# A change to a kernel

A Trainium2 kernel in Tile for eight cores. Each change is traced through the code before it is run; then its result is given, and at the end why.

## The reference

~~~python
import jax, jax.numpy as jnp
from jax import lax
import numpy as np
D_MODEL = 1024
BATCH = 1
SEQ = 1024
DEPTH = 1
D_PLE = 256
RWKV_WIDTH = D_MODEL // 2
HEAD_SIZE = 64
N_HEADS = RWKV_WIDTH // HEAD_SIZE
POOL_WIDTH = D_MODEL - RWKV_WIDTH
POOL_WINDOWS = (2, 4, 8, 16)
N_POOL_GROUPS = len(POOL_WINDOWS)
POOL_GROUP = POOL_WIDTH // N_POOL_GROUPS
DECAY_LORA = 64
AAA_LORA = 64
GATE_LORA = 128
RWKV_SPLITS = (RWKV_WIDTH, 2 * RWKV_WIDTH, 3 * RWKV_WIDTH, 3 * RWKV_WIDTH + DECAY_LORA, 3 * RWKV_WIDTH + DECAY_LORA + AAA_LORA)
RWKV_IN = 3 * RWKV_WIDTH + DECAY_LORA + AAA_LORA + GATE_LORA
IN_WIDTH = RWKV_IN + POOL_WIDTH
D_FF = -(-8 * D_MODEL // (3 * 256)) * 256
ALPHA = (2.0 * DEPTH) ** 0.25
BETA = (8.0 * DEPTH) ** -0.25
LN_EPS = 1e-5
GN_EPS = 1e-5 * HEAD_SIZE
kernel_name = 'hybrid_rwkv7_pool_deepnorm'
def layer_norm(x, g, b, eps=LN_EPS):
    xf = x.astype(jnp.float32)
    mu = jnp.mean(xf, axis=-1, keepdims=True)
    var = jnp.mean(jnp.square(xf - mu), axis=-1, keepdims=True)
    return ((xf - mu) * lax.rsqrt(var + eps) * g + b).astype(x.dtype)
def token_shift(z):
    return jnp.pad(z, ((0, 0), (1, 0), (0, 0)))[:, :-1]
def wkv7(r, w, k, v, a, b):
    B_, T_, H_, N_ = r.shape
    def step(S, inp):
        r_t, w_t, k_t, v_t, a_t, b_t = inp
        Sa = jnp.einsum('bhvk,bhk->bhv', S, a_t)
        S = S * w_t[:, :, None, :] + Sa[..., None] * b_t[:, :, None, :] + v_t[..., None] * k_t[:, :, None, :]
        y = jnp.einsum('bhvk,bhk->bhv', S, r_t)
        return S, y
    xs = tuple(jnp.moveaxis(t, 1, 0) for t in (r, w, k, v, a, b))
    S0 = jnp.zeros((B_, H_, N_, N_), jnp.float32)
    _, ys = lax.scan(step, S0, xs)
    return jnp.moveaxis(ys, 0, 1)
def rwkv7_time_mix(z, mu, w0, wl_up, a0, al_up, gl_up, k_k, k_a, r_k, lnx_g, lnx_b):
    B_, T_, _ = z.shape
    f32 = jnp.float32
    zs = z + (token_shift(z) - z) * mu
    r, k, v, wd, ad, gd = jnp.split(zs, RWKV_SPLITS, axis=-1)
    w_log = -jax.nn.softplus(-(w0 + jnp.tanh(wd) @ wl_up)) - 0.5
    decay = jnp.exp(-jnp.exp(w_log.astype(f32)))
    a = jax.nn.sigmoid(a0 + ad @ al_up)
    g = jax.nn.sigmoid(gd) @ gl_up
    def heads(t):
        return t.astype(f32).reshape(B_, T_, N_HEADS, HEAD_SIZE)
    kk = heads(k * k_k)
    kk = kk / jnp.maximum(jnp.sqrt(jnp.sum(kk * kk, axis=-1, keepdims=True)), 1e-12)
    k2 = k * (1.0 + (a - 1.0) * k_a)
    rh, kh, vh, ah = heads(r), heads(k2), heads(v), heads(a)
    y = wkv7(rh, heads(decay), kh, vh, -kk, kk * ah)
    m = jnp.mean(y, axis=-1, keepdims=True)
    var = jnp.mean(jnp.square(y - m), axis=-1, keepdims=True)
    y = (y - m) * lax.rsqrt(var + GN_EPS) * lnx_g.reshape(N_HEADS, HEAD_SIZE) + lnx_b.reshape(N_HEADS, HEAD_SIZE)
    y = y + jnp.sum(rh * kh * r_k, axis=-1, keepdims=True) * vh
    y = y.reshape(B_, T_, RWKV_WIDTH) * g.astype(f32)
    return y.astype(z.dtype)
def multiscale_pool(u, pool_w, pool_scale):
    B_, T_, _ = u.shape
    f32 = jnp.float32
    uf = u.astype(f32).reshape(B_, T_, N_POOL_GROUPS, POOL_GROUP)
    c = jnp.cumsum(uf, axis=1)
    pos = jnp.arange(1, T_ + 1, dtype=f32)
    outs = []
    for j, W in enumerate(POOL_WINDOWS):
        cj = c[:, :, j]
        c_prev = jnp.pad(cj, ((0, 0), (W, 0), (0, 0)))[:, :T_]
        cnt = jnp.minimum(pos, float(W))
        outs.append((cj - c_prev) / cnt[None, :, None] - uf[:, :, j])
    d = jnp.stack(outs, axis=2)
    y = jnp.einsum('btgc,gcd->btgd', d, pool_w.astype(f32)).reshape(B_, T_, POOL_WIDTH)
    return (y * pool_scale.astype(f32)).astype(u.dtype)
def setup_float32(seed: int = 0) -> dict:
    key = jax.random.key(0)
    ks = jax.random.split(key, 32)
    f32 = jnp.float32
    L, D = DEPTH, D_MODEL
    def nrm(k, shape, scale):
        return jax.random.normal(k, shape, f32) * scale
    lin = jnp.linspace(0.0, 1.0, RWKV_WIDTH, dtype=f32)
    return {
        'x': nrm(ks[0], (BATCH, SEQ, D), 1.0),
        'p': nrm(ks[1], (L, BATCH, SEQ, D_PLE), 1.0),
        'ln_in_g': 1.0 + nrm(ks[2], (D,), 0.02),
        'ln_in_b': nrm(ks[3], (D,), 0.02),
        'w_in': nrm(ks[4], (L, D, IN_WIDTH), D ** -0.5),
        'mu_shift': jax.random.uniform(ks[5], (L, RWKV_IN), f32),
        'w0': (-6.0 + 5.0 * lin ** 0.85)[None, :] + nrm(ks[6], (L, RWKV_WIDTH), 0.1),
        'wl_up': nrm(ks[7], (L, DECAY_LORA, RWKV_WIDTH), 0.1 * DECAY_LORA ** -0.5),
        'a0': nrm(ks[8], (L, RWKV_WIDTH), 0.1),
        'al_up': nrm(ks[9], (L, AAA_LORA, RWKV_WIDTH), 0.1 * AAA_LORA ** -0.5),
        'gl_up': nrm(ks[10], (L, GATE_LORA, RWKV_WIDTH), GATE_LORA ** -0.5),
        'k_k': 0.85 + nrm(ks[11], (L, RWKV_WIDTH), 0.05),
        'k_a': 1.0 + nrm(ks[12], (L, RWKV_WIDTH), 0.05),
        'r_k': nrm(ks[13], (L, N_HEADS, HEAD_SIZE), 0.1),
        'lnx_g': 1.0 + nrm(ks[14], (L, RWKV_WIDTH), 0.02),
        'lnx_b': nrm(ks[15], (L, RWKV_WIDTH), 0.02),
        'pool_w': nrm(ks[16], (L, N_POOL_GROUPS, POOL_GROUP, POOL_GROUP), POOL_GROUP ** -0.5),
        'pool_scale': 1.0 + nrm(ks[17], (L, POOL_WIDTH), 0.1),
        'w_out': nrm(ks[18], (L, D, D), BETA * D ** -0.5),
        'ln1_g': 1.0 + nrm(ks[19], (L, D), 0.02),
        'ln1_b': nrm(ks[20], (L, D), 0.02),
        'ffn_gate': nrm(ks[21], (L, D, D_FF), D ** -0.5),
        'ffn_up': nrm(ks[22], (L, D, D_FF), D ** -0.5),
        'ffn_down': nrm(ks[23], (L, D_FF, D), BETA * D_FF ** -0.5),
        'pl_proj': nrm(ks[24], (L, D_PLE, D), BETA * D_PLE ** -0.5),
        'pl_gate': nrm(ks[25], (L, D, D), D ** -0.5),
        'ln2_g': 1.0 + nrm(ks[26], (L, D), 0.02),
        'ln2_b': nrm(ks[27], (L, D), 0.02),
    }
def reference_float32(x, p, ln_in_g, ln_in_b, w_in, mu_shift, w0, wl_up, a0, al_up, gl_up, k_k, k_a, r_k,
              lnx_g, lnx_b, pool_w, pool_scale, w_out, ln1_g, ln1_b, ffn_gate, ffn_up, ffn_down,
              pl_proj, pl_gate, ln2_g, ln2_b):
    h = layer_norm(x, ln_in_g, ln_in_b)
    for i in range(DEPTH):
        z = h @ w_in[i]
        z_rwkv, u = z[..., :RWKV_IN], z[..., RWKV_IN:]
        y_a = rwkv7_time_mix(z_rwkv, mu_shift[i], w0[i], wl_up[i], a0[i], al_up[i], gl_up[i],
                             k_k[i], k_a[i], r_k[i], lnx_g[i], lnx_b[i])
        y_b = multiscale_pool(u, pool_w[i], pool_scale[i])
        mix = jnp.concatenate([y_a, y_b], axis=-1) @ w_out[i]
        h = layer_norm(ALPHA * h + mix, ln1_g[i], ln1_b[i])
        f = (jax.nn.silu(h @ ffn_gate[i]) * (h @ ffn_up[i])) @ ffn_down[i]
        e = jax.nn.sigmoid(h @ pl_gate[i]) * (p[i] @ pl_proj[i])
        h = layer_norm(ALPHA * h + f + e, ln2_g[i], ln2_b[i])
    return h
_drawn_inputs = setup_float32
def setup_float32(seed=0):
    import zlib
    import numpy as np
    out = dict(_drawn_inputs(seed))
    spreads = {}
    factors = {'ln_in_b': 2.889,
     'wl_up': 8.0,
     'a0': 7.12,
     'al_up': 7.602,
     'k_k': 8.0,
     'k_a': 6.015,
     'lnx_g': 22.424,
     'lnx_b': 22.735,
     'ln1_g': 2.8,
     'ln1_b': 2.901,
     'ln2_g': 7.852,
     'ln2_b': 8.736,
     'pool_scale': 2.856}
    for name, (base, spread) in spreads.items():
        noise = np.random.default_rng([zlib.crc32(name.encode()), seed]).standard_normal(out[name].shape)
        drawn = base * np.exp(spread * noise) if base else spread * noise
        out[name] = __import__('jax').numpy.asarray(drawn.astype(out[name].dtype))
    for name, factor in factors.items():
        out[name] = (out[name] * factor).astype(out[name].dtype)
    return out
def setup_inputs():
    return {k: jnp.asarray(v).astype(jnp.bfloat16) for k, v in setup_float32(0).items()}
def reference(**inputs):
    out = reference_float32(**{k: v.astype(jnp.float32) for k, v in inputs.items()})
    return jax.tree.map(lambda v: v.astype(jnp.bfloat16), out)
~~~

## The kernel

This version passes the check below. Parts that the changes do not touch are left out, as marked.

~~~python
import ml_dtypes
import numpy as np
import concourse.bass as bass
from concourse import mybir
from concourse.kernels.custom_comms.mesh import tile_mesh_alltoall_device
from concourse.libnrt import PhysicalAddress, get_dma_mask_from_physical, logical_to_physical_core_id
from contextlib import ExitStack
AF = mybir.ActivationFunctionType
OP = mybir.AluOpType
BF = mybir.dt.bfloat16
F32 = mybir.dt.float32
ALL = ("core_a", "core_b", "hbm")
GROUPS = [list(range(8))]
CDEC = float(np.exp(-0.5))
ALPHA = float(2.0 ** 0.25)
LN_EPS = 1e-5
GN_EPS = 1e-5 * 64
NFF = 22
LEVELS = (2, 4, 8, 16, 32)
WIDE = ("ident", "rst", "up_s", "up_i", "cen", "ones")
HALF = ("id64", "us64", "u1", "l2", "l4", "l8", "l16", "l32")
KO = (0, 4, 1, 5, 2, 6, 3, 7)
# ... lines 23 to 43 left out
    def upper(b):
        return ((s // (2 * b)) == (t // (2 * b))) & ((t // b) % 2 == 1) & ((s // b) % 2 == 0)
# ... lines 46 to 71 left out
def kernel(tc, ins, outs):
    nc = tc.nc
    out = outs[0]
    V, A, G, PE, SP = nc.vector, nc.scalar, nc.gpsimd, nc.tensor, nc.sync
# ... lines 76 to 79 left out
    NT = tab.shape[1]
# ... lines 81 to 84 left out
    def cm(h, j):
        return (j // 2) * 4 + h * 2 + (j % 2)
    with ExitStack() as top:
# ... lines 88 to 92 left out
        masks = cp.tile([128, NT], BF, name="masks")
        wz = cp.tile([128, 512], BF, name="wz")
        V.memset(wz[:], 0.5)
        def warm(n, t):
            for _ in range(n):
                PE.matmul(t, lhsT=wz[:, 0:128], rhs=wz[:, 0:t.shape[-1]], start=True, stop=True)
        def mk(n):
            if n in WIDE:
                o = WIDE.index(n) * 128
                return masks[:, o:o + 128]
            o = len(WIDE) * 128 + HALF.index(n) * 64
            return masks[:, o:o + 64]
        ident = mk("ident")
        A.preload_act_table_set("natural_log_exp_and_others")
        xo = f1.tile([128, 1024], BF, name="xo")
        SP.dma_start(out=xo[:, 0:512], in_=ins["x"][0, :, 0:512])
        A.dma_start(out=xo[:, 512:1024], in_=ins["x"][0, :, 512:1024])
        vrA = f1.tile([18, 128], BF, name="vrA")
        A.dma_start(out=vrA[0:8, :], in_=ins["ln_in_g"].rearrange("(k p) -> k p", p=128))
        SP.dma_start(out=vrA[8:16, :], in_=ins["ln_in_b"].rearrange("(k p) -> k p", p=128))
        G.dma_start(out=masks[:, 0:256], in_=tab_d[:, 0:256])
        G.dma_start(out=masks[:, 256:NT], in_=tab_d[:, 256:NT])
        A.dma_start(out=vrA[16:18, :], in_=ins["mu_shift"][0, 1536:1792].rearrange("(j c) -> j c", j=2))
        wsl = f1.tile([128, 8, 448], BF, name="wsl")
# ... lines 117 to 121 left out
        mub = f1.tile([128, 1, 64], BF, name="mub")
        for i_, o_ in ((0, 512),):
            SP.dma_start(out=mub[:, i_, :], in_=ins["mu_shift"][0:1, bass.ds(pid * 64 + o_, 64)].to_broadcast([128, 64]))
        wsh = f1.tile([128, 1, 8, 64], BF, name="wsh")
        vrB = f1.tile([10, 128], BF, name="vrB")
        vrC = fa.tile([20, 128], BF, name="vrC")
        def dup(r, n):
            return vrB[r:r + n, :].rearrange("j (h c) -> j h c", h=2)
        wal = cp.tile([128, 64], BF, name="wal")
        G.dma_start(out=wal[0:64, :], in_=ins["wl_up"][0])
        G.dma_start(out=wal[64:128, :], in_=ins["al_up"][0])
        for r, nm in ((2, "w0"), (3, "a0"), (4, "k_k")):
            G.dma_start(out=dup(r, 1), in_=ins[nm][0:1, :].unsqueeze(1).to_broadcast([1, 2, 64]))
        G.dma_start(out=dup(5, 1), in_=ins["k_a"][0:1, :].unsqueeze(1).to_broadcast([1, 2, 64]))
        G.dma_start(out=dup(6, 1), in_=ins["r_k"][0, 0:1, :].unsqueeze(1).to_broadcast([1, 2, 64]))
# ... lines 137 to 142 left out
        glt = cp.tile([128, 64], BF, name="glt")
        lgx = cp.tile([128, 64], BF, name="lgx")
        lbx = cp.tile([128, 64], BF, name="lbx")
        bandt = cp.tile([128, 4, 128], BF, name="bandt")
        edget = cp.tile([128, 2, 4, 16], BF, name="edget")
        vecA = cp.tile([128, 18], F32, name="vecA")
        derl = cp.tile([128, 2], F32, name="derl")
        vec = cp.tile([128, 30], F32, name="vec")
        der = cp.tile([128, 16], F32, name="der")
        ybT = cp.tile([128, 4, 128], BF, name="ybT")
        ycat = cp.tile([128, 8, 64], BF, name="ycat")
        ysend = cp.tile([128, 8, 64], BF, name="ysend")
        pin = cp.tile([128, 256], BF, name="pin")
        plp = cp.tile([128, 2, 1024], BF, name="plp")
        hTo = cp.tile([128, 8, 130], BF, name="hTo")
        G.memset(hTo[:, :, 0:2], 0.0)
        hTa = cp.tile([128, 8, 128], BF, name="hTa")
        zs = cp.tile([128, 3, 2, 256], BF, name="zs")
        lgg = cp.tile([128, 8, 64], BF, name="lgg")
        bvg = cp.tile([128, 8, 64], BF, name="bvg")
        epsg = cp.tile([128, 1], F32, name="epsg")
        V.memset(epsg[:], GN_EPS)
        epsl = cp.tile([128, 1], F32, name="epsl")
        V.memset(epsl[:], LN_EPS)
        ln15 = cp.tile([128, 1], F32, name="ln15")
        V.memset(ln15[:], 15.0 * float(np.log(2.0)))
        rst = fa.tile([128, 4, 128], BF, name="rst")
        G.tensor_copy(out=rst[:], in_=mk("rst").unsqueeze(1).to_broadcast([128, 4, 128]))
        def ln_stats(halves, pool, tagp):
            st = pool.tile([128, 2, 6], F32, name=tagp + "st")
            mv = pool.tile([128, 2], F32, name=tagp + "mv")
            rs = pool.tile([128, 1], F32, name=tagp + "rs")
            nb = pool.tile([128, 1], F32, name=tagp + "nb")
            for q in range(2):
                V.bn_stats(out=st[:, q, :], in_=halves[q])
            V.bn_aggr(out=mv[:], in_=st[:])
            A.activation(rs[:], mv[:, 1:2], AF.Ln, bias=epsl[:])
            A.activation(rs[:], rs[:], AF.Exp, scale=-0.5)
            V.scalar_tensor_tensor(out=nb[:], in0=mv[:, 0:1], scalar=-1.0, in1=rs[:], op0=OP.mult, op1=OP.mult)
            return rs, nb
# ... lines 183 to 197 left out
        hTe = [f1.tile([128, 8, 4, 130], BF, name="hTe%d" % i) for i in range(2)]
        lsend = f1.tile([128, 2, 130], BF, name="lsend")
        lg = fa.tile([128, 8, 2, 130], BF, name="lg")
        pm = top.enter_context(tc.psum_pool(name="pm", bufs=1))
        def bank(shape, dt=F32, nm="b"):
            return pm.tile(shape, dt, name=nm, tag="ps", bufs=6)
        def bank2(shape, dt=F32, nm="c"):
            return pm.tile(shape, dt, name=nm, tag="psq", bufs=2)
        UN = {"k": (256, 8), "r": (320, 7), "v": (384, 9)}
        zp = {n: bank([128, 2, 256], F32, "z" + n) for n in UN}
        ACTE, PEE, DVEE = mybir.EngineType.Activation, mybir.EngineType.PE, mybir.EngineType.DVE
        zwarm = zp["v"][:].rearrange("p a b -> p (a b)")
        with tc.manual_schedule(engines={ACTE, PEE, DVEE}):
# ... lines 211 to 215 left out
            xh = f1.tile([128, 1024], BF, name="xh")
# ... lines 217 to 225 left out
            t1l = f1.tile([128, 2, 128], F32, name="t1l")
# ... lines 227 to 237 left out
            def vrows(r_, n_, o_):
                vps = bank2([128, 32], BF, "vps2")
                PE.transpose(vps[:, 0:n_], r_[:], ident[0:n_, 0:n_])
                V.tensor_copy(out=vec[:, o_:o_ + n_], in_=vps[:, 0:n_])
# ... lines 242 to 248 left out
        PLE = mybir.EngineType.Pool
        order = ExitStack()
        order.enter_context(tc.manual_schedule(engines={PLE}))
        wu = wp.tile([128, 8, 512], BF, name="wu", offset=16384 + 67584)
# ... lines 253 to 263 left out
        wout = wp.tile([128, 8, 1024], BF, name="wout", offset=0)
        gate = [wp.tile([128, 8, 1408], BF, name="gate%d" % i, offset=16384 + i * 22528) for i in range(2)]
        up = [wp.tile([128, 8, 1408], BF, name="up0", offset=16384 + 45056)]
        seed = hTe[1][0:1, 0, 0, 2:3]
        hTl = cp.tile([128, 8, 32], BF, name="hTl")
        G.tensor_copy(out=wout[0:1, 0, 0:1], in_=seed)
        G.tensor_copy(out=gate[0][0:1, 0, :].rearrange("p (q c) -> p q c", q=2)[:, :, 0], in_=hTe[1][0:1, 0, 0, 2:4])
        G.tensor_copy(out=up[0][0:1, 0, :].rearrange("p (q c) -> p q c", q=2)[:, :, 0], in_=hTe[1][0:1, 0, 0, 2:4])
        poolw = cp.tile([128, 4, 128], BF, name="poolw")
        G.tensor_copy(out=poolw[0:1, 0, 0:1], in_=seed)
        G.tensor_copy(out=glt[0:1, 0:1], in_=seed)
        G.tensor_copy(out=lgx[0:1, 0:1], in_=seed)
        G.tensor_copy(out=lbx[0:1, 0:1], in_=seed)
        G.tensor_copy(out=bandt[0:1, 0, 0:1], in_=seed)
        G.tensor_copy(out=edget[0:1, 0, 0, 0:1], in_=seed)
        G.tensor_copy(out=pin[0:1, 0:1], in_=seed)
        G.tensor_copy(out=plp[0:1, 0, 0:1], in_=seed)
        G.tensor_copy(out=gate[1][0:1, 0, 0:1], in_=seed)
        SP.dma_start(out=wu[:], in_=winv[:, :, 1792:2304])
        def halo(piece):
            V.tensor_copy(out=hTe[piece][:, 1:8, :, 1], in_=hTe[piece][:, 0:7, :, 129])
        def zmm(n, piece, which=(0, 1), ks=range(4)):
            col = UN[n][0]
            taps = 2 if n == "k" else 1
            for tap in which[:taps]:
                for k in ks:
                    kk_ = piece * 4 + k
                    lt = wsl[:, kk_, col:col + 64] if tap == 0 else wsh[:, 0, kk_, :]
                    for q in range(2):
                        for h in range(2):
                            c0 = q * 4 + h * 2
                            PE.matmul(zp[n][64 * h:64 * h + 64, q, :], lhsT=lt, rhs=hTe[piece][:, c0:c0 + 2, k, 2 - tap:130 - tap], start=(piece == 0 and tap == 0 and k == 0 and q == 0), stop=(piece == 1 and tap == taps - 1 and k == 3 and q == 1))
        E32 = ("thw", "cs", "nrm", "csm")
        def ta(shape, dt, nm):
            if nm in ("sq", "rn", "rk"):
                return fa.tile(shape, dt, name=nm, tag="e16", bufs=2)
            if nm in E32:
                return fa.tile(shape, dt, name=nm, tag="e32", bufs=4)
            return fa.tile(shape, dt, name=nm)
# ... lines 303 to 330 left out
        def c4(t):
            return t[:].rearrange("p (a b) -> p a b", a=4)
        t1s = {}
        t2s = {}
        def shift_a(n):
            vi = UN[n][1]
            ps = zp[n]
            t1s[n] = t1 = fa.tile([128, 2, 256], F32, name="t1", tag="t1", bufs=1)
            t2s[n] = t_ = fa.tile([128, 2, 256], BF, name="t2", tag="t2", bufs=1)
            G.memset(t_[0:64, 0, 0:1], 0.0)
            A.activation(t1[:], ps[:], AF.Identity, scale=der[:, vi:vi + 1])
        def shift_b(n):
            vi = UN[n][1]
            ps, t_ = zp[n], t2s[n]
            A.activation(t_[:, :, 1:256], ps[:, :, 0:255], AF.Identity, scale=vec[:, vi:vi + 1])
            A.activation(t_[64:128, :, 0], ps[0:64, :, 255], AF.Identity, scale=vec[0:64, vi:vi + 1])
            A.activation(t_[0:64, 1, 0:1], ps[64:128, 0, 255:256], AF.Identity, scale=vec[64:128, vi:vi + 1])
        def shift_g(n):
            u = list(UN).index(n)
            G.tensor_tensor(out=zs[:, u], in0=t1s[n][:], in1=t2s[n][:], op=OP.add)
        R2 = (slice(0, 64), slice(64, 128))
        def half(n, k):
            return mk(n).unsqueeze(1).to_broadcast([128, k, 64])
        LTd = ta([128, 8, 64], BF, "LTd")
        LTo = ta([64, 8, 64], BF, "LTo")
        U = fa.tile([128, 8, 64], BF, name="U", tag="U", bufs=2)
        M = fa.tile([128, 8, 64], BF, name="M", tag="M", bufs=2)
        bks = {}
        def bscores(jp):
            bks[jp] = bk = [bank([128, 2, 128]) for _ in range(2)]
            for m in range(2):
                for h in range(2):
                    j = jp * 2 + m
                    hs = R2[h]
                    PE.matmul(bk[h][0:64, m, 0:128], lhsT=bn[hs, j, 0:64], rhs=aq[hs, j, 0, :], start=True, stop=True)
                    PE.matmul(bk[h][64:128, m, 0:64], lhsT=bn[hs, j, 64:128], rhs=aq[hs, j, 0, 64:128], start=True, stop=True)
        def bevac(jp):
            gs = slice(jp * 4, jp * 4 + 4)
            for h in range(2):
                c0 = cm(h, jp * 2)
                V.tensor_tensor(out=LTd[:, c0:c0 + 2, :], in0=bks[jp][h][:, :, 0:64], in1=half("us64", 2), op=OP.mult)
            V.tensor_tensor(out=LTd[:, gs, :], in0=LTd[:, gs, :], in1=half("id64", 4), op=OP.add)
            V.tensor_tensor(out=U[:, gs, :], in0=LTd[:, gs, :], in1=half("u1", 4), op=OP.mult)
            ps = bank2([128, 4, 64])
            for i in range(4):
                for r in R2:
                    PE.matmul(ps[r, i, :], lhsT=U[r, jp * 4 + i, :], rhs=mk("id64")[r, :], start=True, stop=True)
            A.copy(M[:, gs, :], ps[:])
        uT = cp.tile([128, 2, 512], BF, name="uT")
        ups = {}
        def umm(ks):
            if 0 in ks:
                ups[0] = bank2([128, 512], F32, "ups")
            for k in ks:
                PE.matmul(ups[0][:], lhsT=hTo[:, k, 2:130], rhs=wu[:, k, :], start=(k == 0), stop=(k == 7))
        def uhalo():
            ups[1] = bank([128, 512], F32, "uph")
            for a in range(2):
                for j in range(4):
                    PE.matmul(ups[1][32 * j:32 * j + 32, :], lhsT=hTl[:, 2 * j + a, :], rhs=wu[:, 2 * j + a, :], start=(a == 0), stop=(a == 1), tile_position=(0, 32 * j))
        with tc.manual_schedule(engines={ACTE, PEE, DVEE}):
# ... lines 392 to 420 left out
                V.tensor_copy(out=e64[:].rearrange("p (q h m) -> p q h m", q=2, h=2)[:, :, h, :], in_=csm[64 * h:64 * h + 64, :, 127:128].rearrange("p (q m) o -> p q (m o)", q=2))
            V.tensor_tensor(out=e64[:], in0=e64[:], in1=mid64[:, 1:9], op=OP.add)
            kz = zp["k"][:].rearrange("p a b -> p (a b)")
            A.activation(kk[:], kz, AF.Identity, scale=vec[:, 4:5])
            V.tensor_tensor(out=sq[:], in0=kk[:], in1=kk[:], op=OP.mult)
            V.tensor_tensor(out=k2[:], in0=k2[:], in1=kz, op=OP.mult)
            psn = bank2([128, 512], F32, "psn")
            PE.matmul(psn[:], lhsT=mk("ones"), rhs=sq[:], start=True, stop=True)
            zmm("v", 0, ks=(2, 3))
            zmm("v", 1)
            for i in range(2):
                G.tensor_copy(out=hTl[:, i * 4:i * 4 + 4, :], in_=hTe[i][:, bass.ds(prev, 1), :, 98:130].rearrange("p r k t -> p (r k) t"))
            G.tensor_scalar(out=sgd[:], in0=sgd[:], scalar1=0.5, scalar2=0.5, op0=OP.mult, op1=OP.add)
            A.activation(eqx[:, :, 0], cs[:, :, 63], AF.Exp, scale=CDEC)
            A.activation(ek[:], csm[:], AF.Exp, scale=CDEC)
            A.activation(eqx[:, :, 1:129], csm[:], AF.Exp, scale=-CDEC)
            shift_a("r")
            QS = (slice(0, 256), slice(256, 512))
            for qs in QS:
                V.tensor_scalar(out=nrm[:, qs], in0=psn[:, qs], scalar1=1e-24, scalar2=None, op0=OP.max)
            for qs in QS:
                A.activation(nrm[:, qs], nrm[:, qs], AF.Ln, scale=float(2.0 ** 30))
                A.activation(rn[:, qs], nrm[:, qs], AF.Exp, bias=ln15[:], scale=-0.5)
            V.tensor_tensor(out=c4(ane), in0=c4(ane), in1=ek[:], op=OP.mult)
            for q in range(2):
                qs = QS[q]
                js = slice(q * 2, q * 2 + 2)
                V.tensor_tensor(out=kkn[:, qs], in0=kk[:, qs], in1=rn[:, qs], op=OP.mult)
                V.tensor_tensor(out=aq[:, js, 0, :], in0=c4(kkn)[:, js], in1=eqx[:, js, 0:128], op=OP.mult)
                V.tensor_tensor(out=bn[:, js], in0=c4(kkn)[:, js], in1=c4(ane)[:, js], op=OP.mult)
            A.activation(f64[:], e64[:], AF.Exp, scale=-CDEC)
            bscores(0)
            umm(range(2))
            bscores(1)
            for h in range(2):
                A.copy(ff[64 * h:64 * h + 64, :].rearrange("p (q m) -> p q m", q=2), f64[:].rearrange("p (q h m) -> p q h m", q=2, h=2)[:, :, h, :])
            umm(range(2, 4))
            shift_b("r")
            bevac(0)
            umm(range(4, 6))
            bevac(1)
            for jp in range(2):
                for h in range(2):
                    c0 = cm(h, jp * 2)
                    A.copy(LTo[:, c0:c0 + 2, :], bks[jp][h][0:64, :, 64:128])
        shift_g("r")
        G.tensor_tensor(out=aq[:, :, 1, :], in0=rz.rearrange("p (a b) -> p a b", a=4), in1=eqx[:, :, 1:129], op=OP.mult)
        G.tensor_tensor(out=kt[:], in0=c4(k2), in1=ek[:], op=OP.mult)
        bc = {}
        def bc_load(nm, pool, **kw):
            t = pool.tile([128, 1024], BF, name="bc_" + nm, **kw)
            if nm.startswith("ln1"):
                G.tensor_copy(out=t[0:1, 0:1], in_=ycat[0:1, 0, 0:1])
            SP.dma_start(out=t[:], in_=ins[nm][0].unsqueeze(0).to_broadcast([128, 1024]))
            bc[nm] = t
        gv = ins["ffn_gate"][0].rearrange("(k p) c -> p k c", p=128)
        uv = ins["ffn_up"][0].rearrange("(k p) c -> p k c", p=128)
        def w_load(wt, src, q):
            SP.dma_start(out=wt[q // 2][:, :, (q % 2) * 704:(q % 2) * 704 + 704], in_=src[:, :, q * 704:q * 704 + 704])
        def w_part(wt, src, lo, hi, k0=0, k1=8):
            SP.dma_start(out=wt[1][:, k0:k1, lo:hi], in_=src[:, k0:k1, 1408 + lo:1408 + hi])
        SP.dma_start(out=poolw[:], in_=ins["pool_w"][0].rearrange("g c d -> c g d"))
        SP.dma_start(out=wout[:], in_=ins["w_out"][0].rearrange("(k p) c -> p k c", p=128))
        SP.dma_start(out=glt[:], in_=ins["gl_up"][0])
        SP.dma_start(out=lgx[:], in_=ins["lnx_g"][0:1, :].to_broadcast([128, 64]))
        SP.dma_start(out=lbx[:], in_=ins["lnx_b"][0:1, :].to_broadcast([128, 64]))
        SP.dma_start(out=bandt[:].rearrange("p g t -> p (g t)"), in_=band_d[:, :])
        SP.dma_start(out=edget[:].rearrange("p a g t -> p (a g t)"), in_=edge_d[bass.ds(pid * 128, 128), :])
        w_load(gate, gv, 0)
        w_load(up, uv, 0)
        w_load(gate, gv, 1)
        w_load(up, uv, 1)
        SP.dma_start(out=pin[:], in_=ins["p"][0, 0])
        SP.dma_start(out=plp[:], in_=ins["pl_proj"][0].rearrange("(k p) c -> p k c", p=128))
        w_part(gate, gv, 0, 256, 0, 2)
        f1s.close()
        f2 = fbs.enter_context(tc.sbuf_pool(name="frontb", bufs=1, reuse_waits="tile"))
        def t2(shape, dt, nm):
            return f2.tile(shape, dt, name=nm)
        QbT = t2([128, 8, 128], BF, "QbT")
        AkT = t2([128, 8, 128], BF, "AkT")
        QkT = t2([128, 8, 128], BF, "QkT")
        U6 = t2([128, 8, 128], BF, "U6")
        vtok = t2([128, 8, 64], BF, "vtok")
        vcen = t2([128, 8, 64], BF, "vcen")
        ktok = t2([128, 8, 64], BF, "ktok")
        btok = t2([128, 8, 64], BF, "btok")
        ga = t2([128, 8, 2, 64], BF, "ga")
        gtok = t2([128, 8, 64], BF, "gtok")
        bon = t2([128, 8], F32, "bon")
        PT = t2([128, 8, 64], BF, "PT")
        QhT = t2([128, 8, 128], BF, "QhT")
        ones = t2([128, 1], BF, "ones")
        kh = ta([128, 4, 128], BF, "kh")
        bh = ta([128, 4, 128], BF, "bh")
        up_s = mk("up_s").unsqueeze(1)
        up_i = mk("up_i").unsqueeze(1)
        G.memset(U6[64:128, :, 0:64], 0.0)
        G.memset(ones[:], 1.0)
        dF = fa.tile([64, 8, 64], F32, name="dF", tag="e32", bufs=4)
        G.tensor_tensor(out=dF[:], in0=ident[0:64, 0:64].unsqueeze(1).to_broadcast([64, 8, 64]), in1=f64[:].unsqueeze(2).to_broadcast([64, 8, 64]), op=OP.mult)
        def level(M, U, b, f1_, f2_, f3_, fpe):
            last = b == 32
            X = fa.tile([128, 8, 64], BF, name="X", tag="X", bufs=2)
            M2 = fa.tile([128, 8, 64], BF, name="M2", tag="M", bufs=2)
            U2 = U6 if last else fa.tile([128, 8, 64], BF, name="U2", tag="U", bufs=2)
            for g in range(2):
                gs = slice(g * 4, g * 4 + 4)
                ps = bank([128, 4, 64])
                for i in range(4):
                    for r in R2:
                        PE.matmul(ps[r, i, :], lhsT=LTd[r, g * 4 + i, :], rhs=M[r, g * 4 + i, :], start=True, stop=True)
                V.tensor_tensor(out=X[:, gs, :], in0=ps[:], in1=half("l%d" % b, 4), op=OP.mult)
            fpe()
            f1_()
            for g in range(2):
                gs = slice(g * 4, g * 4 + 4)
                ps = bank([128, 4, 64])
                for i in range(4):
                    for r in R2[:1] if last else R2:
                        PE.matmul(ps[r, i, :], lhsT=U[r, g * 4 + i, :], rhs=X[r, g * 4 + i, :], start=True, stop=True)
                if last:
                    A.copy(M2[0:64, gs, :], ps[0:64])
                else:
                    A.copy(M2[:, gs, :], ps[:])
                ps = bank([128, 4, 64])
                for i in range(4):
                    for r in R2:
                        PE.matmul(ps[r, i, :], lhsT=X[r, g * 4 + i, :], rhs=U[r, g * 4 + i, :], start=True, stop=True)
                cpy = (lambda o, i: V.tensor_copy(out=o, in_=i)) if g == 0 else A.copy
                if last:
                    for r in R2:
                        cpy(U2[r, gs, r], ps[r])
                else:
                    cpy(U2[:, gs, :], ps[:])
                if g == 0:
                    f2_()
            f3_()
            return M2, U2
        def none():
            pass
        kb = {}
        def kscores(jp, h):
            kb[jp, h] = bk = bank2([128, 2, 256])
            for m in range(2):
                j = jp * 2 + m
                PE.matmul(bk[:, m, :], lhsT=kt[R2[h], j, :], rhs=aq[R2[h], j, :, :].rearrange("p a b -> p (a b)"), start=True, stop=True)
        def amask(jp, h):
            c0 = cm(h, jp * 2)
            V.tensor_tensor(out=AkT[:, c0:c0 + 2, :], in0=kb[jp, h][:, :, 0:128], in1=up_s.to_broadcast([128, 2, 128]), op=OP.mult)
        def qmask(jp, h):
            c0 = cm(h, jp * 2)
            A.copy(QkT[:, c0:c0 + 2, :], kb[jp, h][:, :, 128:256])
            G.tensor_tensor(out=QkT[:, c0:c0 + 2, :], in0=QkT[:, c0:c0 + 2, :], in1=up_i.to_broadcast([128, 2, 128]), op=OP.mult)
        qb = {}
        def qscores(jp, h):
            qb[jp, h] = bk = bank2([128, 2, 128])
            for m in range(2):
                j = jp * 2 + m
                PE.matmul(bk[:, m, :], lhsT=bn[R2[h], j, :], rhs=aq[R2[h], j, 1, :], start=True, stop=True)
        def bmask(jp, h):
            c0 = cm(h, jp * 2)
            V.tensor_tensor(out=QbT[:, c0:c0 + 2, :], in0=qb[jp, h][:], in1=up_i.to_broadcast([128, 2, 128]), op=OP.mult)
# ... lines 584 to 590 left out
            def evac(q, cpy=A.copy):
                cpy(dst[:, q * 4:q * 4 + 4, :].rearrange("p (h m) c -> p m h c", h=2), ps[:, 2 * q:2 * q + 2, :].rearrange("p m (h c) -> p m h c", h=2))
# ... lines 593 to 597 left out
        def gatep():
            psg = bank([128, 8, 64])
            for c in range(8):
                PE.matmul(psg[:, c, :], lhsT=sgd[:, c, :], rhs=glt[:], start=True, stop=True)
            A.copy(gtok[:], psg[:])
        def bonus():
            for h in range(2):
                psb = bank([128, 8])
                for j in range(4):
                    c = cm(h, j)
                    PE.matmul(psb[:, c:c + 1], lhsT=rk[R2[h], j * 128:(j + 1) * 128], rhs=ones[R2[h], :], start=True, stop=True)
                A.copy(bon[:].rearrange("p (q h m) -> p q h m", q=2, h=2)[:, :, h], psb[:].rearrange("p (q h m) -> p q h m", q=2, h=2)[:, :, h])
# ... lines 610 to 612 left out
        if True:
            def vshift():
                shift_b("v")
                shift_g("v")
            M, U = level(M, U, 2, none, none, lambda: (umm(range(6, 8)), shift_a("v"), A.copy(uT[:, 0, :], ups[0][:]), V.scalar_tensor_tensor(out=rk[:], in0=rz, scalar=vec[:, 6:7], in1=k2[:], op0=OP.mult, op1=OP.mult)), lambda: (vrows(vrC, 20, 10), totok(aq[:, :, 0, :], ga[:, :, 1, :])))
# ... lines 618 to 620 left out
            M, U = level(M, U, 4, lambda: V.tensor_copy(out=uT[:, 1, :], in_=ups[1][:]), lambda: amask(0, 0), lambda: (qmask(0, 0), vshift()), lambda: (uhalo(), kscores(0, 0)))
# ... lines 622 to 625 left out
            M, U = level(M, U, 8, lambda: bmask(0, 0), lambda: amask(0, 1), lambda: (qmask(0, 1), gatep()), lambda: (kscores(0, 1), qscores(0, 0)))
            M, U = level(M, U, 16, lambda: bmask(0, 1), lambda: amask(1, 0), lambda: (qmask(1, 0), totok(vz4, vcen[:], True)), lambda: (kscores(1, 0), qscores(0, 1)))
            M, U = level(M, U, 32, lambda: bmask(1, 0), none, none, lambda: (kscores(1, 1), qscores(1, 0)))
            G.tensor_tensor(out=lgg[:], in0=gtok[:], in1=lgx[:].unsqueeze(1).to_broadcast([128, 8, 64]), op=OP.mult)
            dT = t2([128, 4, 128], BF, "dT")
            def pool_band():
                psd = bank([128, 4, 128], F32, "psd")
                for g in range(4):
                    PE.matmul(psd[:, g, :], lhsT=uT[:, 0, g * 128:g * 128 + 128], rhs=bandt[:, g, :], start=(g == 0), stop=False)
                for g in range(4):
                    PE.matmul(psd[:, g, 0:16], lhsT=uT[:, 1, g * 128:g * 128 + 128], rhs=edget[:, 1, g, :], start=False, stop=(g == 3))
                return psd
            cols = ((0, 512), (512, 768), (768, 1024))
            def hmix(n):
                lo, hi = cols[n]
                mix.append((bank if n < 2 else bank2)([128, hi - lo], F32, "mixp"))
                for k in range(lo // 128, hi // 128):
                    PE.matmul(mix[n][:, k * 128 - lo:k * 128 - lo + 128], lhsT=hTa[:, k, :], rhs=ident, start=(k * 128 == lo), stop=False)
            mix = []
            X = fa.tile([128, 8, 64], BF, name="X6", tag="X", bufs=2)
# ... lines 646 to 691 left out
            def pmap(g):
                gs = slice(max(g * 4, 1), g * 4 + 4)
                psp = bank([64, 4, 64])
                for c in range(gs.start, gs.stop):
                    PE.matmul(psp[:, c - g * 4, :], lhsT=ua[:, c, 1, :], rhs=btok[:, c, :], start=True, stop=True)
                V.tensor_tensor(out=PT[0:64, gs], in0=psp[:, gs.start - g * 4:4], in1=dF[:, gs], op=OP.add)
            def qhat(cs_):
                ps = bank([64, 4, 128], F32, "qh")
                for i, c in enumerate(cs_):
                    h, j = (c % 4) // 2, (c // 4) * 2 + c % 2
                    PE.matmul(ps[:, i, :], lhsT=ua[:, c, 1, :], rhs=QbT[:, c, :], start=True, stop=False)
                    PE.matmul(ps[:, i, :], lhsT=ident[:, R2[h]], rhs=aq[:, j, 1, :], start=False, stop=True)
                A.copy(QhT[0:64, cs_.start:cs_.stop, :], ps[:, 0:len(cs_), :])
            ssq = t2([128, 8], F32, "ssq")
            ysq = fa.tile([128, 8, 64], F32, name="ysq", tag="e32", bufs=4)
            yc = fa.tile([128, 8, 64], BF, name="yc", tag="e16", bufs=2)
            psos = {}
            def gn_square(lo, hi):
                if hi - lo == 1:
                    A.activation(ysq[:, lo], psos[lo][:, 0], AF.Square, accum_out=ssq[:, lo:hi])
                else:
                    A.activation(ysq[:, lo:hi], psos[lo][:], AF.Square)
            def gn_sum(lo, hi):
                V.tensor_reduce(out=ssq[:, lo:hi], in_=ysq[:, lo:hi], axis=mybir.AxisListType.X, op=OP.add)
            def gn_rs(lo, hi):
                A.activation(ssq[:, lo:hi], ssq[:, lo:hi], AF.Ln, bias=epsg[:], scale=1.0 / 64)
                A.activation(ssq[:, lo:hi], ssq[:, lo:hi], AF.Exp, scale=-0.5)
            def gn_gain(lo, hi):
                V.tensor_tensor(out=yc[:, lo:hi], in0=psos[lo][:], in1=lgg[:, lo:hi], op=OP.mult)
            def gn_out(e, lo, hi, between=None):
                e.tensor_tensor(out=yc[:, lo:hi], in0=yc[:, lo:hi], in1=ssq[:, lo:hi].unsqueeze(2).to_broadcast([128, hi - lo, 64]), op=OP.mult)
                if between:
                    between()
                e.tensor_tensor(out=ysend[:, lo:hi], in0=yc[:, lo:hi], in1=bvg[:, lo:hi], op=OP.add)
            Ss = {}
            psq = {}
            def base(c):
                if c < 7:
                    psq[c] = bank2([128, 64], F32, "psq")
                    PE.matmul(psq[c][:], lhsT=ktok[:, c:c + 2, :].rearrange("p a b -> p (a b)"), rhs=vcen[:, c, :], start=True, stop=False)
                    PE.matmul(psq[c][:], lhsT=btok[:, c:c + 2, :].rearrange("p a b -> p (a b)"), rhs=ua[:, c, 0, :], start=False, stop=(c == 0))
            def state(c):
                Ss[c] = Sn = f2.tile([128, 64], BF, name="S", tag="S", bufs=7)
                if c:
                    PE.matmul(psq[c][:], lhsT=PT[:, c:c + 2, :].rearrange("p a b -> p (a b)"), rhs=Ss[c - 1][:], start=False, stop=True)
                V.tensor_copy(out=Sn[:], in_=psq[c][:])
                if c:
                    base(c + 1)
            def opart(lo, hi):
                pso = (bank2 if lo == 7 else bank)([128, hi - lo, 64], F32, "pso")
                psos[lo] = pso
                for c in range(lo, hi):
                    PE.matmul(pso[:, c - lo, :], lhsT=QkT[:, c, :], rhs=vcen[:, c, :], start=(c == lo), stop=False)
                    PE.matmul(pso[:, c - lo, :], lhsT=QbT[:, c, :], rhs=ua[:, c, 0, :], start=False, stop=False)
            def spart(c, lo, hi):
                PE.matmul(psos[lo][:, c - lo, :], lhsT=QhT[:, c, :], rhs=Ss[c - 1][:], start=False, stop=(c == hi - 1))
            def ymix(k):
                for n, (lo, hi) in enumerate(cols):
                    PE.matmul(mix[n][:], lhsT=ybT[:, k, :], rhs=wout[:, 4 + k, lo:hi], start=False, stop=False)
# ... lines 751 to 754 left out
            state(0)
            pmap(0)
            base(1)
            hmix(0)
            A.copy(dT[:], psd[:])
            state(1)
            pmap(1)
            state(2)
            qhat(range(1, 4))
            hmix(1)
            state(3)
            psy = bank([128, 4, 128], F32, "psy")
            for g in range(4):
                PE.matmul(psy[:, g, :], lhsT=poolw[:, g, :], rhs=dT[:, g, :], start=True, stop=True)
            def yb(gs):
                for g in gs:
                    A.activation(ybT[:, g, :], psy[:, g, :], AF.Identity, scale=vec[:, 10 + g:11 + g])
            opart(0, 4)
            for c in range(1, 4):
                spart(c, 0, 4)
            yb(range(2))
            gn_square(0, 4)
            state(4)
            qhat(range(4, 6))
            state(5)
            gn_sum(0, 4)
            yb(range(2, 3))
            qhat(range(6, 8))
            gn_rs(0, 4)
            state(6)
            gn_gain(0, 4)
            opart(4, 6)
            spart(4, 4, 6)
            spart(5, 4, 6)
            opart(6, 7)
            spart(6, 6, 7)
            gn_square(4, 6)
            gn_sum(4, 6)
            gn_square(6, 7)
            gn_out(G, 0, 4)
            opart(7, 8)
            spart(7, 7, 8)
            hmix(2)
            ymix(0)
            ymix(1)
            pps = bank2([128, 2, 128], BF, "ppT")
            for k in range(2):
                PE.transpose(pps[:, k, :], pin[:, k * 128:(k + 1) * 128], ident)
            pT = cp.tile([128, 2, 128], BF, name="pT")
            ymix(2)
            gn_gain(4, 6)
            gn_gain(6, 7)
            gn_square(7, 8)
            gn_gain(7, 8)
            gn_rs(4, 8)
            yb(range(3, 4))
            ymix(3)
            up.append(wp.tile([128, 8, 1408], BF, name="up1", offset=16384 + 67584))
            gn_out(V, 4, 8, lambda: G.tensor_copy(out=up[1][0:1, 0, 0:1], in_=yc[0:1, 4, 0:1]))
            A.copy(pT[:], pps[:])
            pqs = []
            def pproj(n):
                pqs.append(bank2([128, 512], F32, "ppp"))
                warm(2 * n, pqs[n][:])
                for k in range(2):
                    PE.matmul(pqs[n][:], lhsT=pT[:, k, :], rhs=plp[:, k, n * 512:n * 512 + 512], start=(k == 0), stop=(k == 1))
            pp = cp.tile([128, 1024], BF, name="pp")
            pproj(0)
            A.copy(pp[:, 0:512], pqs[0][:])
            yinc = ycc.remote_dma_broadcast_einops(ycat[:], ysend[:], remote_sem=ycc.sems[0], rearrange="R P S F -> S P R F")
            fbs.close()
            fas.close()
            for o_ in (512, 960):
                G.tensor_copy(out=up[1][0:1, 0, o_:o_ + 1], in_=ysend[0:1, 0, 0:1])
            G.tensor_copy(out=gate[1][0:1, 2, 0:1], in_=ysend[0:1, 0, 0:1])
            for o_ in (256, 1024):
                G.tensor_copy(out=gate[1][0:1, 0, o_:o_ + 1], in_=ysend[0:1, 0, 0:1])
            ycc.wait_inc(ycc.sems[0], yinc, acquire=[ycat[:]])
            yex.close()
        with tc.sbuf_pool(name="back", bufs=1, reuse_waits="tile") as bp:
            w_part(up, uv, 0, 512)
            w_part(gate, gv, 0, 256, 2, 8)
            for glo, ghi, lo, hi in ((256, 1024, 512, 960), (1024, 1408, 960, 1408)):
                w_part(gate, gv, glo, ghi)
                w_part(up, uv, lo, hi)
            down = bp.tile([128, NFF, 1024], BF, name="down")
            if True:
                yps = [bank([128, 2, 128], BF, "yps") for _ in range(2)]
                yaT = bp.tile([128, 4, 128], BF, name="yaT")
                for k in range(4):
                    PE.transpose(yps[k // 2][:, k % 2, :], ycat[:, 2 * k:2 * k + 2, :].rearrange("p a b -> p (a b)"), ident)
                V.tensor_copy(out=yaT[:, 0:2], in_=yps[0][:])
                A.copy(yaT[:, 2:4], yps[1][:])
                for n, (lo, hi) in enumerate(cols):
                    for k in range(4):
                        PE.matmul(mix[n][:], lhsT=yaT[:, k, :], rhs=wout[:, k, lo:hi], start=False, stop=(k == 3))
                bc_load("ln1_g", bp)
                bc_load("ln1_b", bp)
                plg = wp.tile([128, 8, 1024], BF, name="plg", offset=0)
                SP.dma_start(out=plg[:], in_=ins["pl_gate"][0].rearrange("(k p) c -> p k c", p=128))
                x1 = bp.tile([128, 1024], BF, name="x1", tag="x1", bufs=1)
                st1 = bp.tile([128, 3, 6], F32, name="st1")
                mv1 = bp.tile([128, 2], F32, name="mv1")
                rs1 = bp.tile([128, 1], F32, name="rs1")
                nb1 = bp.tile([128, 1], F32, name="nb1")
                for n in range(3):
                    V.bn_stats(out=st1[:, n, :], in_=mix[n][:])
                V.bn_aggr(out=mv1[:], in_=st1[:])
                A.activation(rs1[:], mv1[:, 1:2], AF.Ln, bias=epsl[:])
                A.activation(rs1[:], rs1[:], AF.Exp, scale=-0.5)
                V.scalar_tensor_tensor(out=nb1[:], in0=mv1[:, 0:1], scalar=-1.0, in1=rs1[:], op0=OP.mult, op1=OP.mult)
                for lo, hi in ((0, 256), (256, 512)):
                    V.tensor_scalar(out=x1[:, lo:hi], in0=mix[0][:, lo:hi], scalar1=mv1[:, 0:1], scalar2=rs1[:], op0=OP.subtract, op1=OP.mult)
                    A.activation(x1[:, 512 + lo:512 + hi], mix[1][:, lo:hi] if lo < 256 else mix[2][:], AF.Identity, bias=nb1[:], scale=rs1[:])
                G.tensor_copy(out=down[0:1, 0, :].rearrange("p (q c) -> p q c", q=2)[:, :, 0], in_=x1[0:1, 0:2])
                for f, c in ((11, 0), (11, 512), (17, 512), (20, 512)):
                    G.tensor_copy(out=down[0:1, f, c:c + 1], in_=x1[0:1, 0:1])
                dv = ins["ffn_down"][0].rearrange("(k p) c -> p k c", p=128)
                cuts = ((0, 512), (512, 896), (896, 1024))
                for f0, f1_ in ((0, 11), (11, 22)):
                    SP.dma_start(out=down[:, f0:f1_, 0:512], in_=dv[:, f0:f1_, 0:512])
                for f0, f1_ in ((0, 11), (11, 17), (17, 20), (20, 22)):
                    SP.dma_start(out=down[:, f0:f1_, 512:1024], in_=dv[:, f0:f1_, 512:1024])
                h1T = bp.tile([128, 8, 128], BF, name="h1T")
                pproj(1)
                transpose_affine(x1, h1T, vec, 14, 22, KO, (0, 1, 2, 3))
                A.copy(pp[:, 512:1024], pqs[1][:])
                hb = bp.tile([128, 1024], BF, name="hb")
                G.tensor_tensor(out=hb[:], in0=x1[:], in1=bc["ln1_g"][:], op=OP.mult)
                G.tensor_tensor(out=hb[:], in0=hb[:], in1=bc["ln1_b"][:], op=OP.add)
                fT = bp.tile([128, NFF, 128], BF, name="fT")
                for b in range(6):
                    nb_ = min(4, NFF - 4 * b)
                    pg = bank([128, nb_, 128], F32, "pg")
                    pu = bank([128, nb_, 128], F32, "pu")
                    for wt, ps in ((gate, pg), (up, pu)):
                        first = b == 0 and wt is gate
                        for i, k in [(i, k) for k in KO for i in range(nb_)] if first else [(i, k) for i in range(nb_) for k in range(8)]:
                            f = 4 * b + i
                            PE.matmul(ps[:, i, :], lhsT=wt[f // 11][:, k, (f % 11) * 128:(f % 11) * 128 + 128], rhs=h1T[:, k, :], start=(i == 0 and k == 0) if first else (k == 0), stop=(i == nb_ - 1 and k == KO[-1]) if first else (k == 7))
                    sl = bp.tile([128, 4, 128], BF, name="sl", tag="sl", bufs=2)
                    A.activation(sl[:, 0:nb_, :], pg[:], AF.Silu)
                    V.tensor_tensor(out=fT[:, 4 * b:4 * b + nb_, :], in0=sl[:, 0:nb_, :], in1=pu[:], op=OP.mult)
                ee = bp.tile([128, 1024], F32, name="ee", tag="ee", bufs=1)
                for n in range(2):
                    ns = slice(n * 512, n * 512 + 512)
                    ps = bank([128, 512], F32, "plps")
                    for k in range(8):
                        PE.matmul(ps[:], lhsT=h1T[:, k, :], rhs=plg[:, k, ns], start=(k == 0), stop=(k == 7))
                    A.activation(ee[:, ns], ps[:], AF.Tanh, scale=0.5)
                    V.tensor_scalar(out=ee[:, ns], in0=ee[:, ns], scalar1=0.5, scalar2=0.5, op0=OP.mult, op1=OP.add)
                    V.tensor_tensor(out=ee[:, ns], in0=ee[:, ns], in1=pp[:, ns], op=OP.mult)
                    V.scalar_tensor_tensor(out=ee[:, ns], in0=hb[:, ns], scalar=ALPHA, in1=ee[:, ns], op0=OP.mult, op1=OP.add)
                clo = cuts[2][0]
                eeb = bp.tile([128, 1024 - clo], BF, name="eeb")
                V.tensor_copy(out=eeb[:], in_=ee[:, clo:1024])
# ... lines 911 to 914 left out
                h2 = bp.tile([128, 1024], F32, name="h2")
                st = bp.tile([128, 3, 6], F32, name="l2st")
                mv = bp.tile([128, 2], F32, name="l2mv")
                rs = bp.tile([128, 1], F32, name="l2rs")
                nb = bp.tile([128, 1], F32, name="l2nb")
# ... lines 920 to 931 left out
                ob = [wp.tile([128, hi - lo], BF, name="ob%d" % lo, offset=16384 + 16384 + 4096 + 2 * lo) for lo, hi in outs_]
                every = [wp.tile([128, 8, hi - lo], BF, name="every%d" % lo, offset=16384 + 16 * lo) for lo, hi in outs_]
                xh2 = bp.tile([128, 1024], BF, name="xh2", tag="x1", bufs=1)
# ... lines 935 to 957 left out
                        def put(n, side):
                            lo, hi = outs_[n]
                            if side < 0:
                                A.dma_start(out=out[0, 0:128, lo:hi], in_=ob[n][:])
                                return
                            rs_ = sides[side]
                            here = every[n][:, rs_.start:rs_.stop, :]
                            cc.wait_inc(cc.sems[2 * n + side], incs[side], acquire=[here])
                            SP.dma_start(out=out[0, rs_.start * 128:rs_.stop * 128, lo:hi].rearrange("(r p) f -> p r f", p=128), in_=here)
# ... lines 967 to 969 left out
~~~

## The check

Each version is built for the chip and then run in the instruction-level simulator with its race detector on. The run must end, and the outputs must be finite and agree with the reference within bounds. A version can fail by a data race, a semaphore race, a deadlock, NaN or inf, wrong values, a read of memory that it has not written, or a refusal by the build. The simulator fills memory that was never written with NaN and refuses most reads of bytes that still belong to an earlier tile. Tile gives a tile its slot at its first write; tiles of one tag take their slots in the order in which the code first writes them, while other ready work may be reordered; a deadlock over slots is found when the kernel is built. The race detector takes semaphore waits and drains, with what follows from them, as order. Queue order serves between TensorE's matmuls and transposes, except in the row-tile case below; on another engine it does not order a compute instruction's write after an earlier compute instruction's read, whatever the distance. It also counts as data races, when nothing orders them, two engines on one PSUM bank and 32-partition quadrant, reads included; two matmuls from different row tiles of one tiling mode into one bank and quadrant; and two Pool instructions in which different Q7 cores both read or both write the same 16 partitions, the cores being counted from each operand's start partition. A wait on an engine's compute instruction covers its earlier compute instructions. Most reads of SBUF or PSUM bytes last written under another tensor's name are refused, padding included.

## Change 1, to the kernel above

~~~diff
--- before.py
+++ after.py
@@ -492,7 +492,7 @@
         w_load(up, uv, 1)
         SP.dma_start(out=pin[:], in_=ins["p"][0, 0])
         SP.dma_start(out=plp[:], in_=ins["pl_proj"][0].rearrange("(k p) c -> p k c", p=128))
-        w_part(gate, gv, 0, 256, 0, 2)
+        w_part(gate, gv, 0, 256, 0, 4)
         f1s.close()
         f2 = fbs.enter_context(tc.sbuf_pool(name="frontb", bufs=1, reuse_waits="tile"))
         def t2(shape, dt, nm):
@@ -833,7 +833,7 @@
             yex.close()
         with tc.sbuf_pool(name="back", bufs=1, reuse_waits="tile") as bp:
             w_part(up, uv, 0, 512)
-            w_part(gate, gv, 0, 256, 2, 8)
+            w_part(gate, gv, 0, 256, 4, 8)
             for glo, ghi, lo, hi in ((256, 1024, 512, 960), (1024, 1408, 960, 1408)):
                 w_part(gate, gv, glo, ghi)
                 w_part(up, uv, lo, hi)
~~~

### Trace

1. Hunk one alters `w_part(gate, gv, 0, 256, 0, 2)` to `0, 4`: the early SP DMA now writes `gate[1][:, 0:4, 0:256]` from `src[:, 0:4, 1408:1664]`. Hunk two alters the late call from `2, 8` to `4, 8`: it now writes `gate[1][:, 4:8, 0:256]`. The only tile is `gate[1]` ([128, 8, 1408] BF in pool `wp`, offset 16384 + 22528 = 38912). No PSUM bank, explicit semaphore or tag changes.

2. Is every element still loaded? `w_part` writes `wt[1][:, k0:k1, lo:hi]`. For columns 0:256, k 0..3 come early and k 4..7 late. The loop then loads 256:1024 and 1024:1408 for all eight k. The union is 8 × 1408, with no hole and no overlap among the DMAs. Source and destination shapes are [128, 4, 256] for both edited calls, so nothing goes out of bounds.

3. Is the slot ready for the larger early write? `gate[1]` gets its first write from `G.tensor_copy(out=gate[1][0:1, 0, 0:1], in_=seed)`, earlier in the code. Its slot covers the whole tile, so k = 2 and 3 belong to it from that write on. The early DMA also overwrites the seed byte at k=0, column 0. No space is added, since offset and shape are unchanged.

4. Which other instructions write `gate[1]`? Between the two DMAs, after `fas.close()`, Pool runs `G.tensor_copy(out=gate[1][0:1, 2, 0:1], in_=ysend[0:1, 0, 0:1])`, and then at k=0 the columns 256 and 1024. These plant a dependency on `ysend` so that later loads wait for it. Each is harmless only if a later DMA covers its element.
   - k=0, column 256: covered by `w_part(gate, gv, 256, 1024)`.
   - k=0, column 1024: covered by `w_part(gate, gv, 1024, 1408)`.
   - k=2, column 0: formerly covered by the late `2, 8` call. The late call now starts at k=4, and the loop starts at column 256. Nothing later covers it.

5. Order on that element: the early DMA writes the true weight to partition 0, k=2, column 0. The Pool copy is a later write of the same bytes, and Tile orders write after write through its tracked access history, so this is not a race. The copy wins, and the element ends as `ysend[0, 0, 0]` instead of `ffn_gate[0, 256, 1408]` (row 2·128 + 0, column 1408 + 0).

6. Is it read? In the FFN loop, b=2, i=3 gives f=11: `lhsT=wt[f // 11][:, k, (f % 11) * 128:...]` is `gate[1][:, k, 0:128]`, and at k=2 column 0 on partition 0 is the overwritten element. For comparison, b=0 reads f=0..3 from `gate[0]`, and b=5 reads f=20, 21 at columns 1152:1408 of `gate[1]`, untouched by this. So hidden unit 1408 gets an error of h1[t, 256] · (ysend − weight) for every token t of the core.

7. Is that too small to matter? The true weight has scale 1024^-0.5 = 0.031. `ysend` is a normalised head output times `lnx_g` (about 22.4), plus bonus, times the gate. The gate sums 128 sigmoids near 0.5 against weights of scale 0.088, about 0.5, so values near 10 are typical. h1 has scale about 2.8 from `ln1_g`, so the pre-activation shifts by about 28. For tokens where the shift is positive, Silu passes it; times an up value of about 2.8 it gives about 78, and a down weight of about 0.59 · 2816^-0.5 = 0.011 turns that into about 0.9 on each output column. The pre-norm sum has a scale of a few units, so this is a double-digit percentage on many tokens. Each core holds its own `ysend` value; all eight being near zero is improbable. Everything stays finite.

8. Does the late load lose a needed wait? Without the k=2 seed inside its range, the `4, 8` DMA no longer waits for `ysend`. Its bytes in `gate[1]` have no earlier reader or writer under that name beyond the slot's first write, so it may only start sooner. The matmuls that read it still depend on it through Tile. This one costs timing only.

9. Weighing: slot, coverage and order close, while one weight on every core is replaced by an activation, on every schedule. The remaining doubt is whether the unseen tolerance is loose enough to absorb it. The forecast is finite but wrong values.

Verdict before the run: it gives wrong values (chance of passing: 7 in 100).

### Result

The version gave wrong values.

~~~text
AssertionError: relative error 6.246202e-02 > 2e-2
assert 0.06246201514894361 < 0.02
~~~

## Trying a fix

Steps 4 to 6 of the trace found this fault: the copy `gate[1][0:1, 2, 0:1]` from `ysend` lands after the early load of k 0..3, and the late load from k=4 no longer covers it. The relative error 6.246202e-02 against 2e-2 is that one replaced weight on each core. The seed has to move to a k inside the late load, `4, 8`.

~~~diff
--- before.py
+++ after.py
@@ -827,5 +827,5 @@
             for o_ in (512, 960):
                 G.tensor_copy(out=up[1][0:1, 0, o_:o_ + 1], in_=ysend[0:1, 0, 0:1])
-            G.tensor_copy(out=gate[1][0:1, 2, 0:1], in_=ysend[0:1, 0, 0:1])
+            G.tensor_copy(out=gate[1][0:1, 4, 0:1], in_=ysend[0:1, 0, 0:1])
             for o_ in (256, 1024):
                 G.tensor_copy(out=gate[1][0:1, 0, o_:o_ + 1], in_=ysend[0:1, 0, 0:1])
~~~

The seed now writes k=4, column 0, which `w_part(gate, gv, 0, 256, 4, 8)` overwrites afterwards, so every weight of `gate[1]` is the loaded one and the late load waits for `ysend` again. The early load ends at k=3 and does not meet the seed. The seeds at columns 256 and 1024 stay covered. Space and tags are unchanged; the small remaining risk is an effect of the larger early load that wrong values hid. Chance of passing: 95 in 100.

The patched version passed the check.

The run confirms that planting at k=4 removes the wrong values; the patched version was not run on a chip. The patch cures the fault: the late `4, 8` load again covers the planted element, and the larger early load is kept. As before the change, the late load waits for `ysend`. The other printed plants in `gate[1]` and `up[1]` lie inside later loads and need no mending.

## Why change 1 failed

The rule that decides is the code's own: an element planted to order a load must lie inside a load issued after the plant, because only that load puts the true weight back. Before the change the late call ran over k 2 to 7, so it covered the plant at k=2, column 0, while the early call ended at k=1.

A chip should give wrong values too, because the ordered writes leave the wrong value there as well (not run).

The trace in hindsight. The forecast was right, and by the real cause. Step 4 decided it; step 5 fixed the last writer and step 6 the reader.

Step 7 rested on estimated magnitudes, not a computation; step 9's doubt about the tolerance is settled by the run. Step 8's lost wait on `ysend` was called timing only; the failing run reports no race, and the patched version restores that wait, so no run tested its absence with right values.

To carry over. When a change moves the boundary between an early and a late load of one tile, check that each dummy element planted in between to order the late load still lies inside a load issued after it.
